# A change to a kernel

A Trainium2 kernel in raw Bass. Each change is traced through the code before it is run; then its result is given, and at the end why.

## The inputs

From the reference program:

~~~python
D_MODEL = 2048
BATCH = 1
SEQ = 512
DEPTH = 1
DEC_BATCH = 1
DEC_SEQ = 256
PAST_LEN = 128
ATTN_HEADS = 16
ATTN_HEAD_DIM = 128
ATTN_WIDTH = ATTN_HEADS * ATTN_HEAD_DIM
DILATED_PATTERNS = ((128, 1), (512, 4), (2048, 16))
N_BUCKETS = 32
BUCKET_MAX_DIST = 1024
SSM_HEADS = 32
SSM_HEAD_DIM = 64
SSM_WIDTH = SSM_HEADS * SSM_HEAD_DIM
SSM_GROUPS = 4
SSM_HEADS_PER_GROUP = SSM_HEADS // SSM_GROUPS
SSM_STATE = 128
CONV_WIDTH = 5
CHUNK = 128
CONV_CH = SSM_WIDTH + 2 * SSM_GROUPS * SSM_STATE
MIX_WIDTH = ATTN_WIDTH + SSM_WIDTH
IN_COLS = 4 * ATTN_WIDTH + SSM_WIDTH + CONV_CH + 2 * SSM_HEADS
EPS = 1e-6
kernel_name = "hybrid_dilated_attn_ssd_encoder"
_drawn_inputs = setup_inputs
def setup_inputs(seed: int = 0) -> dict:
    key = jax.random.key(seed)
    ks = jax.random.split(key, 16)
    f32 = jnp.float32
    dt0 = jnp.exp(jax.random.uniform(ks[8], (DEPTH, SSM_HEADS), f32) * (math.log(0.1) - math.log(0.001))
                  + math.log(0.001))
    dt1 = jnp.exp(jax.random.uniform(ks[9], (DEPTH, SSM_HEADS), f32) * (math.log(0.1) - math.log(0.001))
                  + math.log(0.001))
    return {
        "x_prompt": jax.random.normal(ks[0], (BATCH, SEQ, D_MODEL), f32),
        "x_sample": jax.random.normal(ks[1], (DEC_BATCH, DEC_SEQ, D_MODEL), f32),
        "pre_norm_g": 1.0 + 0.1 * jax.random.normal(ks[2], (DEPTH, D_MODEL), f32),
        "w_in": jax.random.normal(ks[3], (DEPTH, D_MODEL, IN_COLS), f32) * D_MODEL ** -0.5,
        "rel_bias_table": 0.5 * jax.random.normal(ks[4], (N_BUCKETS, ATTN_HEADS), f32),
        "attn_norm_g": 1.0 + 0.1 * jax.random.normal(ks[5], (DEPTH, ATTN_WIDTH), f32),
        "conv_w": jax.random.normal(ks[6], (DEPTH, CONV_WIDTH, CONV_CH), f32) * CONV_WIDTH ** -0.5,
        "conv_b": 0.02 * jax.random.normal(ks[7], (DEPTH, CONV_CH), f32),
        "dt_bias_fwd": dt0 + jnp.log(-jnp.expm1(-dt0)),
        "dt_bias_bwd": dt1 + jnp.log(-jnp.expm1(-dt1)),
        "a_log_fwd": jnp.log(jax.random.uniform(ks[10], (DEPTH, SSM_HEADS), f32, 1.0, 16.0)),
        "a_log_bwd": jnp.log(jax.random.uniform(ks[11], (DEPTH, SSM_HEADS), f32, 1.0, 16.0)),
        "d_skip": 1.0 + 0.1 * jax.random.normal(ks[12], (DEPTH, SSM_HEADS), f32),
        "ssm_norm_g": 1.0 + 0.1 * jax.random.normal(ks[13], (DEPTH, SSM_WIDTH), f32),
        "w_out": jax.random.normal(ks[14], (DEPTH, MIX_WIDTH, D_MODEL), f32) * MIX_WIDTH ** -0.5,
        "post_norm_g": 1.0 + 0.1 * jax.random.normal(ks[15], (DEPTH, D_MODEL), f32),
    }
def setup_inputs(seed=0):
    import zlib
    import numpy as np
    out = dict(_drawn_inputs(seed))
    spreads = {}
    factors = {'conv_b': 2.956}
    for name, (base, spread) in spreads.items():
        noise = np.random.default_rng([zlib.crc32(name.encode()), seed]).standard_normal(out[name].shape)
        drawn = base * np.exp(spread * noise) if base else spread * noise
        out[name] = __import__('jax').numpy.asarray(drawn.astype(out[name].dtype))
    for name, factor in factors.items():
        out[name] = (out[name] * factor).astype(out[name].dtype)
    return out
~~~

## The kernel

This version passes the check below. Parts that the changes do not touch are left out, as marked.

~~~python
import math
from contextlib import ExitStack
import numpy as np
import concourse.bass as bass
from concourse import mybir
P = 128
D_MODEL = 2048
SEQ, DEC_SEQ = 512, 256
T = SEQ + DEC_SEQ
HEADS, HEAD_DIM = 16, 128
WINDOWS = ((128, 1), (512, 4), (2048, 16))
N_BUCKETS, BUCKET_MAX_DIST = 32, 1024
# ... lines 13 to 21 left out
HALF_T = T // 2
# ... lines 23 to 34 left out
ZX_V, ZX_ZA, ZX_ZS, ZX_XS, ZX_Q = 0, 16, 32, 48, 64
# ... lines 36 to 42 left out
PAIR_KINDS = {
    "vq": (P, (COL_V + WIN * P, COL_Q), ((ZX_V + WIN) * P, ZX_Q * P)),
    "v": (2 * P, tuple(COL_V + (WIN + n - 1) * P for n in range(2)), tuple((ZX_V + WIN + n - 1) * P for n in range(2))),
# ... lines 46 to 59 left out
SBUF_AT = 1152
# ... lines 61 to 104 left out
    rel = np.arange(BROW) - (SEQ - 1)
    count = sum(((rel % dil == 0) & (np.abs(rel) <= win // 2)).astype(np.int64) for win, dil in WINDOWS)
    hot = np.zeros((N_BUCKETS + 1, BROW), np.float32)
    hot[t5_bucket(rel), np.arange(BROW)] = 1.0
    hot[N_BUCKETS] = np.where(count > 0, np.log(np.maximum(count, 1)), NEG)
    return sq, hot
def encoder(nc, x_prompt, x_sample, pre_g, w_in, rel_table, attn_g, conv_w, conv_b, dtb_f, dtb_b,
            alog_f, alog_b, d_skip, ssm_g, w_out, post_g, squares, hots,
            zx_scr, y12_scr, t_scr, u_scr, brow_scr, strip_scr, loc_scr, er_scr, cb_scr, y_prompt, y_sample):
    f32, f32r = mybir.dt.float32, mybir.dt.float32r
    ALU, ACT, AX = mybir.AluOpType, mybir.ActivationFunctionType, mybir.AxisListType
    ds = bass.ds
    ctx = ExitStack()
    with ctx:
        place = [SBUF_AT]
        def sb(name, shape, dt=f32):
            n = 4
            for d in shape[1:]:
                n *= d
            place[0] += n
            return nc.alloc_sbuf_tensor_at(name, shape, dt, offset=place[0] - n)
        def sem(name):
            return ctx.enter_context(nc.semaphore(name))
        h_hi = sb("h_hi", [P, KT * T], f32r)
        h_lo_at = place[0]
        h_lo = sb("h_lo", [P, KT * T], f32r)
        h_lo_f = nc.alloc_sbuf_tensor_at("h_lo_f", [P, KT * T], f32, offset=h_lo_at)
        w_raw = sb("w_raw", [P, NCH, KC * P])
        w_hi = sb("w_hi", [P, NCH, KC * P], f32r)
        w_lo = sb("w_lo", [P, NCH, KC * P], f32r)
# ... lines 135 to 140 stand in the diff
        conv_cols = sb("conv_cols", [P, CONV_W * 24])
        vec_cols = sb("vec_cols", [P, 72])
        convb_cols, pre_cols, mix_cols = vec_cols[:, 0:24], vec_cols[:, 24:40], vec_cols[:, 40:72]
        skip_cols = sb("skip_cols", [P, SSM_TILES])
        loc_ssum = sb("loc_ssum", [P, 2 * TT * 64])
        loc_cols = loc_ssum[:, 0:TT * 64]
        coef = sb("coef", [P, PAIRS * 32])
        osq_sum = sb("osq_sum", [P, T])
        cur = sb("cur", [P, 128])
        tap_cur, bias_cur = cur[:, 0:5], cur[:, 5:6]
        mx, nmx, lsum, rinv = (cur[:, 84 + 6 * i:90 + 6 * i] for i in range(4))
        ssq, rx = cur[:, 108:114], cur[:, 114:120]
        stage_at = place[0]
        stage = sb("stage", [P, STAGE])
        T_LO, T_HI = (0, 3072, 7560), (10632, 16776, 13704)
        t_lo, t_hi = ([nc.alloc_sbuf_tensor_at(f"t{r + 1}_{n}", [P, HT], f32r, offset=stage_at + 4 * at)
                       for r, at in enumerate(ats)] for n, ats in (("lo", T_LO), ("hi", T_HI)))
        w_flat = w_raw[:, :, :].rearrange("p a b -> p (a b)")
        raw_a, raw_b, raw_c, raw_d, raw_e = (
            stage[:, 6144:6144 + HW], raw_qk[:, 0:HW], raw_qk[:, HW:2 * HW], raw_qk[:, 2 * HW:3 * HW],
            w_flat[:, 0:HW])
        c1_buf, c2_buf = w_flat[:, HW:HW + T], osq_sum[:, :]
        win_buf = (osq_sum[:, :], raw_qk[:, HW:HW + T])
        at = [0]
        def carve(n):
            at[0] += n
            assert at[0] <= STAGE
            return stage[:, at[0] - n:at[0]]
        XW = T + 8
        xs_raw = carve(XW)
        vT, v_tok, za, xsT, zs = (carve(T) for _ in range(5))
        strip = carve(STRIP)
        probs = carve(4 * SEQ)
        probs_s = carve(2 * DEC_SEQ)
        pT = carve(4 * SEQ)
        pT_s = carve(2 * DEC_SEQ)
        sqT = carve(XW)
        decay = carve(4 * T)
        er = carve(2 * T)
        x_tok = carve(T)
        cb = carve(PAIRS * P + 2 * T)
        conv = sqT
# ... lines 183 to 188 stand in the diff
        pT_hi, pTs_hi = part_at("pT_hi", 4 * SEQ, PT_AT), part_at("pTs_hi", 2 * DEC_SEQ, PT_AT + 4 * SEQ)
        oT, ytmp, ytmp_s, y = probs[:, 0:T], probs[:, T:2 * T], probs[:, 2 * T:2 * T + DEC_SEQ], xsT
        x_rows = [stage[:, t * D_MODEL:(t + 1) * D_MODEL] for t in range(TT)]
        x_junk = stage[:, TT * D_MODEL:(TT + 1) * D_MODEL]
        s0 = (TT + 1) * D_MODEL
        par_a, par_b = stage[0:120, s0:s0 + P], stage[0:72, s0 + P:s0 + 2 * P]
        table = stage[0:33, s0 + 2 * P:s0 + 2 * P + 16]
        hot = stage[0:33, s0 + 512:s0 + 512 + BROW]
        brow = stage[0:16, s0 + 2048:s0 + 2048 + BROW]
        bc_raw = [decay[:, 0:XW], decay[:, XW:2 * XW]]
        bc_conv = [decay[:, 2 * XW:3 * XW], er[:, 0:XW]]
        X_TOK = at[0] - (PAIRS * P + 2 * T) - T
        BC_LO = (stage_at + 4 * 6144, stage_at + 4 * X_TOK)
        BC_HI = (qk_at, qk_at + 4 * 2 * HW)
        bcT = [stage[:, 6144:6144 + T], x_tok]
        bcT_lo, bcT_hi = ([nc.alloc_sbuf_tensor_at(f"bcT_{n}{q}", [P, T], f32r, offset=ats[q])
                           for q in range(2)] for n, ats in (("lo", BC_LO), ("hi", BC_HI)))
        BC_PASSES = ((bcT_hi[0], bcT_hi[1]), (bcT_hi[0], bcT_lo[1]), (bcT_lo[0], bcT_hi[1]))
        dtT = pT[0:64, 0:T]
        W6 = TT * 64
        dx, du, dz, dz2, dp = (pT[:, T:T + W6], pT[:, T + W6:T + 2 * W6], pT[:, T + 2 * W6:T + 3 * W6],
                               probs_s[:, 0:W6], pT_s[:, 0:W6])
        dt_nat, log_dt = du, dz
        by_head = lambda t: t.rearrange("p (q d h c) -> p d c q h", q=16, d=2, h=2, c=TT)
        by_chunk = lambda t: t.rearrange("p (c d q h) -> p d c q h", c=TT, d=2, q=16, h=2)
        coef4 = coef[:, :].rearrange("p (q r h) -> p r q h", q=16, r=PAIRS, h=2)
        dtb_row, a_row = sqT[:, 0:64], sqT[:, 64:128]
        skip_row = sqT[:, 128 + W6:128 + W6 + 32]
        loc_rows = x_tok[0:64, :]
        er_rows = xsT[0:64, 0:T]
        adt = sqT[:, 128:128 + W6]
        MG = GRP * T
        m_hi = [h_hi[:, i * MG:(i + 1) * MG] for i in range(2)]
        m_lo = [h_lo[:, i * MG:(i + 1) * MG] for i in range(2)]
# ... lines 223 to 238 left out
        s_tmp = nc.alloc_sbuf_tensor_at("s_tmp", [P, MG], f32, offset=SBUF_AT)
        s_sum = [s_tmp[:, i * AW:(i + 1) * AW].rearrange("p (k t) -> p k t", k=GRP) for i in range(2)]
        u_buf = (raw_qk[:, 0:MG], stage[:, TT * D_MODEL + 2 * WG:TT * D_MODEL + 2 * WG + MG], h_lo_f[:, 0:MG])
        U_OF = ((0, 1), (0, 2), (0, 1))
        u_tokens = lambda n, th: u_buf[n].rearrange("p (k t) -> p k t", k=GRP)[:, :, th * HALF_T:(th + 1) * HALF_T]
        w2_first = w_raw[:, :, :].rearrange("p a b -> p (a b)")
        w2_second = w2_first
        w2_first = stage[:, 0:WG]
        u_first = [raw_qk[:, k * T:(k + 1) * T] for k in range(GRP)]
        usq = w2_second[:, 0:T]
        diag_att = w2_second[:, T:2 * T]
        diag_ssm = (w2_second[:, 2 * T:2 * T + HALF_T], stage[:, TT * D_MODEL + 2 * WG + MG:TT * D_MODEL + 2 * WG + MG + HALF_T])
        r_att_row = osq_sum[:, :]
        usq_first = (strip[:, 0:T], zs)
        ssum = loc_ssum[:, :]
        g_row = w_raw[:, :, :].rearrange("p a b -> p (a b)")
        x_back = [stage[:, TT * D_MODEL + i * D_MODEL:TT * D_MODEL + (i + 1) * D_MODEL] for i in (2, 0, 1)]
        XB = len(x_back)
        fin_junk = loc_ssum[:, 0:NBW]
        r_cur = coef[:, 0:3 * TT].rearrange("p (a t) -> p a t", a=3)
        fin = coef[:, 3 * TT:(NB + 7) * TT].rearrange("p (a t) -> p a t", t=TT)
        fin_parts, fin_sum, fin_mean, fin_rms = fin[:, 0:NB + 1, :], fin[:, NB + 1, :], fin[:, NB + 2, :], fin[:, NB + 3, :]
        STAT_FIRST, STAT_ATT, STAT_SECOND, STAT_THIRD, STAT_LAST = range(5)
        r_of = lambda j: r_cur[:, min(j, 2), :]
        r_plain = lambda s: r_of(STAT_ATT if s else STAT_FIRST)
        ps = ctx.enter_context(nc.psum_tensor("ps", [P, 8, 512], f32))
        x_in = [sem(f"x_in{t}") for t in range(TT)]
        small_in, hot_in, brow_out = sem("small_in"), sem("hot_in"), sem("brow_out")
        strip_out = sem("strip_out")
        row_in = sem("row_in")
        x_squared, x_ms, x_root, x_rinv, x_scaled = (sem(n) for n in (
            "x_squared", "x_ms", "x_root", "x_rinv", "x_scaled"))
        cols_ready, cols_read, brow_ready, brow_read = (sem(n) for n in (
# ... lines 272 to 277 stand in the diff
        raw_in = [sem(f"raw_in_{n}") for n in "abcd"]
        wsum_done, half_done, snap_done, comb_done, c21_done = (sem(n) for n in (
            "wsum_done", "half_done", "snap_done", "comb_done", "c21_done"))
        c1_out, c2_out, win_out = sem("c1_out"), sem("c2_out"), [sem(f"win_out{i}") for i in range(2)]
        y12_out, y12_in, y12_back = sem("y12_out"), sem("y12_in"), sem("y12_back")
        t_sum, t_hi_done, t_lo_done = sem("t_sum"), sem("t_hi_done"), sem("t_lo_done")
        v_in, xs_in, za_in, zs_in, z_silu = (sem(n) for n in ("v_in", "xs_in", "za_in", "zs_in", "z_silu"))
        qk_hi_done = sem("qk_hi_done")
        tile_done, tile_out = sem("tile_done"), sem("tile_out")
        q0_in, q0_out = sem("q0_in"), sem("q0_out")
        pads = sem("pads")
        bc_conved, bc_silu, bc_hi_done, bc_lo_done, pcb_ready, pcb_read, cb_stored = (sem(n) for n in (
            "bc_conved", "bc_silu", "bc_hi_done", "bc_lo_done", "pcb_ready", "pcb_read", "cb_stored"))
        dt_log, dt_out, dtt_ready, dt_exp_arg, dt_exp, a_exp, adt_ready = (sem(n) for n in (
            "dt_log", "dt_out", "dtt_ready", "dt_exp_arg", "dt_exp", "a_exp", "adt_ready"))
        cum_ready, loc_read, rows_read, coef_exp, coef_done = (sem(n) for n in (
            "cum_ready", "loc_read", "rows_read", "coef_exp", "coef_done"))
        rows_stored = sem("rows_stored")
        strip_in, decay_in, er_in, cb_in = sem("strip_in"), sem("decay_in"), sem("er_in"), sem("cb_in")
        scores_ready, sscores_ready, pt_ready, pts_ready, pv_ready, vt_ready = (sem(n) for n in (
            "scores_ready", "sscores_ready", "pt_ready", "pts_ready", "pv_ready", "vt_ready"))
        biased, negmax, probs_exp, normed, pt_out, pt_lo_done, pts_out, pts_lo_done, v_lo_done = (sem(n) for n in (
            "biased", "negmax", "probs_exp", "normed", "pt_out", "pt_lo_done", "pts_out", "pts_lo_done", "v_lo_done"))
        o_out, o_sq, att_gated, ua_stored, vt_out = (sem(n) for n in (
            "o_out", "o_sq", "att_gated", "ua_stored", "vt_out"))
        conved, xs_silu, xt_ready, xt_out, xsc_done, decay_arg, decay_exp, wmat_done = (sem(n) for n in (
            "conved", "xs_silu", "xt_ready", "xt_out", "xsc_done", "decay_arg", "decay_exp", "wmat_done"))
        off_ready, off_read, diag_ready, diag_read, y_gated, ys_stored = (sem(n) for n in (
            "off_ready", "off_read", "diag_ready", "diag_read", "y_gated", "ys_stored"))
        dve_seq = sem("dve_seq")
# ... lines 308 to 587 left out
        def _(pe):
            pe.wait_ge(small_in, 16 * 6)
            nc.tensor.transpose(ps[:, 7, 0:120], par_a, ident[0:120, 0:120])
            nc.tensor.transpose(ps[:, 7, 128:200], par_b, ident[0:72, 0:72]).then_inc(cols_ready, 1)
# ... lines 592 to 605 left out
            for half in range(2):
                for k in range(KT):
# ... lines 608 to 610 left out
                    for q in range(3):
# ... lines 612 to 614 left out
                        last = nc.tensor.transpose(ps[:, 2 + n % TURN, q * P:(q + 1) * P],
                                                   x_rows[t][:, k * P:(k + 1) * P], ident)
# ... lines 617 to 694 left out
            def dt_transposes():
                pe.wait_ge(dt_out, 1)
                pe.wait_ge(brow_read, 2)
                for c in range(TT):
                    last = nc.tensor.transpose(ps[:, 5, c * 64:(c + 1) * 64], dtT[:, c * P:(c + 1) * P],
                                               ident[0:64, 0:64])
# ... lines 701 to 727 left out
                last.then_inc(cum_ready, 1)
            biases_by_distance()
            bc_tiles(0, None)
            with pe.Fori(0, SSM_GROUPS - 1) as g:
                bc_tiles(g + 1, g)
            QK_PASSES = ((q_hi, k_hi), (q_hi, k_lo), (q_lo, k_hi))
            def slot(s, a, i):
                if a is not None and s == 0:
                    pe.wait_ge(tile_out, tile_of(a, K) + 1)
                    if isinstance(a, int) and a == 0:
                        pe.wait_ge(q0_out, 1)
                    pe.wait_ge(v_lo_done, 2 * a + 2)
                    if not isinstance(a, int) or a > 0:
                        pe.wait_ge(diag_read, a)
                    for t in range(PCH):
                        for n, (q, k) in enumerate(QK_PASSES):
                            last = nc.tensor.matmul(ps[:, 4 + t, :], q[:, t * P:(t + 1) * P], k[:, 0:SEQ],
                                                    start=(n == 0), stop=(n == 2))
                        last.then_inc(scores_ready, 1)
                if a is not None and s == 1:
                    pe.wait_ge(biased, 6 * a + 1)
                    for t in range(2):
                        for n, (q, k) in enumerate(QK_PASSES):
                            last = nc.tensor.matmul(ps[:, 4, t * DEC_SEQ:(t + 1) * DEC_SEQ],
                                                    q[:, SEQ + t * P:SEQ + (t + 1) * P], k[:, SEQ:T],
                                                    start=(n == 0), stop=(n == 2))
                    last.then_inc(sscores_ready, 1)
                if a is not None and s == 2:
                    pe.wait_ge(normed, 6 * a + 4)
                    pe.wait_ge(biased, 6 * a + 6)
                    for b in range(PCH):
                        for t in range(PCH):
                            last = nc.tensor.transpose(ps[:, 4 + b, t * P:(t + 1) * P],
                                                       probs[:, t * SEQ + b * P:t * SEQ + (b + 1) * P], ident)
                        last.then_inc(pt_ready, 1)
                if a is not None and s == 3:
                    pe.wait_ge(normed, 6 * a + 6)
                    pe.wait_ge(pt_lo_done, 4 * a + 1)
                    for b in range(2):
                        for t in range(2):
                            o = b * DEC_SEQ
                            last = nc.tensor.transpose(
                                ps[:, 4, o + t * P:o + (t + 1) * P],
                                probs_s[:, t * DEC_SEQ + b * P:t * DEC_SEQ + (b + 1) * P], ident)
                    last.then_inc(pts_ready, 1)
                if a is not None and s == 3:
                    pe.wait_ge(pt_lo_done, 4 * a + 4)
                    for b in range(PCH):
                        for n, (v, p) in enumerate(((v_hi, pT_hi), (v_hi, pT_lo), (v_lo, pT_hi))):
                            last = nc.tensor.matmul(ps[:, 5, :], v[:, b * P:(b + 1) * P], p[:, b * SEQ:(b + 1) * SEQ],
                                                    start=(b == 0 and n == 0), stop=(b == PCH - 1 and n == 2))
                    last.then_inc(pv_ready, 1)
                if a is not None and s == 4:
                    pe.wait_ge(pts_lo_done, a + 1)
                    for b in range(2):
                        for n, (v, p) in enumerate(((v_hi, pTs_hi), (v_hi, pTs_lo), (v_lo, pTs_hi))):
                            last = nc.tensor.matmul(ps[:, 6, 0:DEC_SEQ], v[:, SEQ + b * P:SEQ + (b + 1) * P],
                                                    p[:, b * DEC_SEQ:(b + 1) * DEC_SEQ],
                                                    start=(b == 0 and n == 0), stop=(b == 1 and n == 2))
                    last.then_inc(pv_ready, 1)
                if a is not None and s == 4:
                    pe.wait_ge(xs_silu, a + 1)
                    for half, bank in ((0, 7), (1, 4)):
                        for q in range(3):
                            c = 3 * half + q
                            last = nc.tensor.transpose(ps[:, bank, q * P:(q + 1) * P],
                                                       xsT[:, c * P:(c + 1) * P], ident)
                        last.then_inc(xt_ready, 1)
                if a is not None and s == 6:
                    pe.wait_ge(o_out, 2 * a + 2)
                    pe.wait_ge(xsc_done, a + 1)
                    pe.wait_ge(cb_in, 16 * (a // 4) + 16)
                    if i is not None:
                        pe.wait_ge(v_lo_done, 2 * i + 2)
                    for sample in (False, True):
                        for d, lc, sc0, n, pair0 in RUNS:
                            if (lc >= PCH) != sample:
                                continue
                            b, o = (7, lc - PCH) if sample else ((6, lc) if d == 0 else (5, lc + 1))
                            for q in range(n):
                                pr = pair0 + q
                                last = nc.tensor.matmul(ps[:, b, o * P:(o + 1) * P], xsc[:, pr * P:(pr + 1) * P],
                                                        cb[:, pr * P:(pr + 1) * P], start=(q == 0),
                                                        stop=(q == n - 1))
                        last.then_inc(off_ready, 1)
                if a is not None and s == 7:
                    pe.wait_ge(off_read, 2 * a + 1)
                    pe.wait_ge(wmat_done, a + 1)
                    for c in range(TT):
                        b, o = (5, c) if c < PCH else (6, c - PCH)
                        for h in range(2):
                            last = nc.tensor.matmul(
                                ps[64 * h:64 * h + 64, b, o * P:(o + 1) * P],
                                x_tok[:, c * P + 64 * h:c * P + 64 * h + 64],
                                decay[:, h * T + c * P:h * T + (c + 1) * P], start=True, stop=True)
                        if c in (PCH - 1, TT - 1):
# ... lines 824 to 836 stand in the diff
                gemm_half(win_chunk(NCH * j), PRO_TILES + j, (1 + j) % 2, half,
                          (lambda: cb_sample(SSM_GROUPS - 1)) if s == 3 else None)
                if s == 2:
                    cb_prompt(SSM_GROUPS - 1)
            def block_half(p, pp, n, bank, hh, hl, start, last):
                pe.wait_ge(w_lo_done, half_of(p, n) + 1)
                for kk in range(KC):
                    k = (n % 2) * KC + kk
                    w_h, w_l = (w[:, n_slot(n, pp), kk * P:(kk + 1) * P] for w in (w_hi, w_lo))
                    for q, (w, h) in enumerate(((w_h, hh), (w_h, hl), (w_l, hh))):
                        ins = nc.tensor.matmul(ps[:, bank, 0:HALF_T], w, h(k),
                                               start=(start and kk == 0 and q == 0), stop=(last and kk == KC - 1 and q == 2),
                                               skip_group_check=True)
                ins.then_inc(half_done, 1)
            def of_h(t, kh, th):
                return lambda k: t[:, (kh * HK + k) * T + th * HALF_T:(kh * HK + k) * T + (th + 1) * HALF_T]
            def of_t(t, r):
                return lambda k: t[r][:, k * HALF_T:(k + 1) * HALF_T]
            def block_product(p, pp, q, b, right, start, t_lo=()):
                hh, hl = right
                for half in range(2):
                    n = 2 * q + half
                    if t_lo:
                        pe.wait_ge(t_lo_done, t_lo[half])
                    block_half(p, pp, n, bank_of(pp, b), hh, hl, start and half == 0, half == 1)
            y11, y21, y22 = ((of_h(h_hi, *kt), of_h(h_lo, *kt)) for kt in ((0, 0), (1, 0), (1, 1)))
            t1, t3 = ((of_t(t_hi, r), of_t(t_lo, r)) for r in (0, 2))
            t2, t4 = (of_t(t_hi, 1), of_h(h_lo, 0, 1)), (of_h(h_hi, 0, 1), of_t(t_lo, 1))
            def pair(p, pp):
                first = isinstance(p, int) and p == 0
# ... lines 867 to 905 left out
            def part(par, slot, bank, t, at=0, n=NBW):
                for k in range(GRP):
                    for p, (m, w) in enumerate(((m_hi, w2_hi), (m_hi, w2_lo), (m_lo, w2_hi))):
                        last = nc.tensor.matmul(
                            ps[:, bank, 0:n], m[par][:, k * T + t * P:k * T + (t + 1) * P],
# ... lines 911 to 913 left out
            def sums_of_squares(j):
# ... lines 915 to 926 left out
                bank, at = (6, 0) if j == STAT_FIRST else (7, HALF_T)
                for t in range(TT):
                    last = nc.tensor.matmul(ps[:, bank, at + t:at + t + 1], src[:, t * P:(t + 1) * P], ones[:, 0:1],
# ... lines 930 to 953 left out
            def block_unit(step, p, i):
# ... lines 955 to 958 left out
                bank = i if chained else 6 + i % 2
# ... lines 960 to 973 left out
                for k in range(GRP):
# ... lines 975 to 981 left out
                    for q, (m, w) in enumerate(((m_h, w_h), (m_h, w_l), (m_l, w_h))):
                        last = nc.tensor.matmul(ps[:, bank, :], m, w, skip_group_check=True,
# ... lines 984 to 1036 left out
        def _(act):
# ... lines 1038 to 1183 left out
                    act.dma_start(er[64 * h:64 * h + 64, :].rearrange("p (d n) -> p d n", d=2)[:, :, P:T],
                                  er_scr.rearrange("(d h) t -> d (h t)", d=2)[:, (2 * a + h) * T + P:(2 * a + h + 1) * T]
                                  .partition_broadcast(64)).then_inc(er_in, 16)
                if a % 4 == 0:
                    act.dma_start(cb, cb_scr[a // 4 * P:(a // 4 + 1) * P, :]).then_inc(cb_in, 16)
            def load_strip(i):
                act.wait_ge(strip_out, 64 * (i // 2) + 64)
                act.dma_start(strip, strip_scr[i * P:(i + 1) * P, :]).then_inc(strip_in, 16)
            def load_zx(dst, base, i, done):
                act.dma_start(dst, zx_scr[(i + base) * P:(i + base + 1) * P, :]).then_inc(done, 16)
            def load_xs(i):
                row = (i + ZX_XS) * P
                act.dma_start(xs_raw[:, 2:2 + SEQ], zx_scr[row:row + P, 0:SEQ]).then_inc(xs_in, 16)
                act.dma_start(xs_raw[:, 6 + SEQ:6 + T], zx_scr[row:row + P, SEQ:T]).then_inc(xs_in, 16)
            def square_first(k):
                if k == 1:
                    act.wait_ge(u_first_in, 16)
                    act.wait_ge(biased, 6 * HEADS)
                    act.wait_ge(y_gated, HEADS - 1)
                if k == 3:
                    act.wait_ge(usq_added, 2)
                nc.scalar.activation(usq_first[(k + 1) % 2], u_first[k], ACT.Square).then_inc(usq_done, 1)
            def store_att(a):
                act.wait_ge(att_gated, a + 1)
                act.dma_start(u_scr[a * P:(a + 1) * P, :], oT).then_inc(ua_stored, 16)
            def store_y(a):
                act.wait_ge(y_gated, a + 1)
                act.dma_start(u_scr[(a + HEADS) * P:(a + HEADS + 1) * P, :], y).then_inc(ys_stored, 16)
            def step(s, a, i, ip=0):
# ... lines 1213 to 1219 stand in the diff
                    load_zx(zs, ZX_ZS, 0, zs_in)
                    load_decays(0)
                if a is not None and s == 0:
                    act.wait_ge(negmax, 2 * a + 1)
                    for t in range(PCH):
                        nc.scalar.activation(probs[:, t * SEQ:(t + 1) * SEQ], probs[:, t * SEQ:(t + 1) * SEQ], ACT.Exp,
                                             bias=nmx[:, t:t + 1], accum_out=lsum[:, t:t + 1]).then_inc(probs_exp, 1)
                    if a > 0:
                        store_y(a - 1)
                        load_decays(a)
                        if i is not None:
                            load_zx(zs, ZX_ZS, a, zs_in)
                if a is not None and s == 1:
                    act.wait_ge(negmax, 2 * a + 2)
                    if i is not None:
                        load_strip(i)
                    for t in range(2):
                        nc.scalar.activation(probs_s[:, t * DEC_SEQ:(t + 1) * DEC_SEQ],
                                             probs_s[:, t * DEC_SEQ:(t + 1) * DEC_SEQ], ACT.Exp,
                                             bias=nmx[:, PCH + t:PCH + t + 1],
                                             accum_out=lsum[:, PCH + t:PCH + t + 1]).then_inc(probs_exp, 1)
                if a is not None and s == 2:
                    for b in range(PCH):
                        act.wait_ge(pt_ready, 4 * a + b + 1)
                        nc.scalar.activation(pT_hi[:, b * SEQ:(b + 1) * SEQ], ps[:, 4 + b, :], ACT.Copy
                                             ).then_inc(pt_out, 1)
                if a is None and s == 5:
                    act.wait_ge(q0_in, 16)
                    nc.scalar.activation(q_hi[:, :], raw_qk[:, T:2 * T], ACT.Copy, scale=Q_SCALE).then_inc(qk_hi_done, 1)
                if a is not None and i is not None and s == 3:
                    tile_ready(tile_of(i, Q))
                    act.wait_ge(sscores_ready, a + 1)
                    tile_hi(parity_of(ip, Q), q_hi, Q_SCALE)
                if a is not None and s == 3:
                    act.wait_ge(pts_ready, a + 1)
                    nc.scalar.activation(pTs_hi[:, :], ps[:, 4, :], ACT.Copy).then_inc(pts_out, 1)
                    if i is None:
                        square_first(1)
                        square_first(2)
                    silu_of_xs(a)
                    if i is not None:
                        load_xs(i)
                        silu_of_gates(a)
                    else:
                        tile_ready(tile_of(HEADS, 0))
                        tile_into(tile_of(HEADS, 0), parity_of(0, 0), za, ACT.Silu)
                    act.wait_ge(pv_ready, 2 * a + 1)
                    nc.scalar.activation(oT[:, 0:SEQ], ps[:, 5, :], ACT.Copy).then_inc(o_out, 1)
                    exp_of_decays(a)
                if a is not None and s == 4:
# ... lines 1270 to 1276 stand in the diff
                        nc.scalar.activation(x_tok[:, half * HALF_T:(half + 1) * HALF_T], ps[:, bank, 0:HALF_T],
                                             ACT.Copy).then_inc(xt_out, 1)
                    act.wait_ge(o_out, 2 * a + 2)
                    act.wait_ge(xs_silu, a + 1)
                    nc.scalar.activation(sqT[:, 0:T], oT, ACT.Square).then_inc(o_sq, 1)
                if i is not None and s == v_step(i):
                    for half, bank in ((0, 5), (1, 6)):
                        act.wait_ge(vt_ready, 2 * i + half + 1)
                        nc.scalar.activation(v_hi[:, half * HALF_T:(half + 1) * HALF_T], ps[:, bank, 0:HALF_T],
                                             ACT.Copy).then_inc(vt_out, 1)
                    if i + 2 < HEADS:
                        for part in range(2):
                            make_strips(i // 2 * 2 + 2, 2 * (i % 2) + part)
                if a is not None and s == 5:
                    store_att(a)
                    if i is not None and i + 1 < HEADS:
                        load_zx(za, ZX_ZA, i, za_in)
                if i is not None and s == 7:
                    tile_ready(tile_of(i, K))
                    tile_hi(parity_of(ip, K), k_hi, 1.0)
            def t_hi_of(n, dst, src):
                act.wait_ge(t_sum, n)
                nc.scalar.activation(dst, src, ACT.Copy).then_inc(t_hi_done, 1)
            def half_hi(p, pp, n):
                src = (raw_a, raw_e, raw_a, raw_c, raw_b, raw_c, raw_d)[n // 2][:, (n % 2) * KC * P:(n % 2 + 1) * KC * P]
                if n // 2 in (0, 3, 6):
                    act.wait_ge(raw_in[{0: 0, 3: 2, 6: 3}[n // 2]], 16 * p + 16)
                else:
                    act.wait_ge(wsum_done, 4 * p + {1: 1, 2: 3, 4: 2, 5: 4}[n // 2])
                if isinstance(p, int) and HP * p + n < NCH:
# ... lines 1307 to 1438 left out
            def diagonals(j, n, halves):
# ... lines 1440 to 1444 left out
                for t in range(TT):
                    at = t % (TT // 2) * P
                    last = nc.scalar.activation(halves[t // (TT // 2)][:, at:at + P], ident, ACT.Copy,
# ... lines 1448 to 1530 left out
        def _(dve):
# ... lines 1532 to 1537 left out
            def copy(dst, src):
                return nc.vector.tensor_copy(dst, src)
# ... lines 1540 to 1558 left out
            copy(conv_cols[:, :], ps[:, 7, 0:120]).then_inc(cols_read, 1)
            copy(vec_cols[:, :], ps[:, 7, 128:200]).then_inc(cols_read, 1)
# ... lines 1561 to 1575 left out
            def biases_out():
                for n in range(2):
                    dve.wait_ge(brow_ready, n + 1)
                    copy(brow[:, n * 512:(n + 1) * 512], ps[0:16, 4 + n, :]).then_inc(brow_read, 1)
# ... lines 1580 to 1597 left out
            def bc_conv_step(g):
                taps = conv_cols[:, :].rearrange("p (k t) -> p k t", k=CONV_W)
                for q in range(2):
                    tile = 2 * g + q
                    ct = 16 + 4 * q + g
                    did(copy(tap_cur, taps[:, :, ds(ct, 1)].rearrange("p k t -> p (k t)")))
                    did(copy(bias_cur, convb_cols[:, ds(ct, 1)]))
# ... lines 1605 to 1613 left out
            def cb_out(g, sample):
                own = cb[:, PAIRS * P:].rearrange("p (d c n) -> p d c n", d=2, c=TT)
                for bank in ((4,) if sample else (4, 5, 6, 7)):
                    dve.wait_ge(pcb_ready, 5 * g + (5 if sample else bank - 3))
                    srcs = (PCH, PCH + 1) if sample else (bank - 4,)
                    for sc in srcs:
                        base = (sc - PCH) * DEC_SEQ if sample else 0
                        first = PCH if sample else 0
                        for d in range(2):
                            o = base + (sc - first) * P
                            last = nc.vector.tensor_tensor(own[:, d, sc, :], ps[:, bank, o:o + P], tri_incl[d],
                                                           ALU.mult)
                        for d, lc, sc0, n, pair0 in RUNS:
                            if sc0 <= sc < sc0 + n:
                                pr, o = pair0 + sc - sc0, base + (lc - first) * P
                                last = copy(cb[:, pr * P:(pr + 1) * P], ps[:, bank, o:o + P])
# ... lines 1630 to 1663 left out
            def locs_and_coefs():
# ... lines 1665 to 1673 left out
                for h in range(2):
                    part = slice(64 * h, 64 * h + 64)
                    did(copy(skip_cols[part, :], skip_row[part, :].rearrange("p (t h) -> p h t", h=2)[:, h, :]))
# ... lines 1677 to 1768 left out
            def step(s, a, i, ip=0):
# ... lines 1770 to 1783 left out
                if i is not None and s == v_step(i):
                    for half, bank in ((0, 5), (1, 6)):
                        part = slice(half * HALF_T, (half + 1) * HALF_T)
                        dve.wait_ge(vt_out, 2 * i + half + 1)
                        nc.vector.tensor_tensor(v_lo[:, part], ps[:, bank, 0:HALF_T], v_hi[:, part].bitcast(f32), ALU.subtract
# ... lines 1789 to 1791 left out
                if s == 0:
# ... lines 1793 to 1795 left out
                    for t in range(PCH):
                        o = SEQ - P - t * P
                        dve.wait_ge(scores_ready, PCH * a + t + 1)
                        nc.vector.tensor_tensor_reduce(
                            out=probs[:, t * SEQ:(t + 1) * SEQ], in0=ps[:, 4 + t, :], in1=strip[:, o:o + SEQ],
# ... lines 1801 to 1805 left out
                if s == 1:
# ... lines 1807 to 1809 left out
                    for t in range(PCH):
                        nc.vector.tensor_scalar(probs[:, t * SEQ:(t + 1) * SEQ], probs[:, t * SEQ:(t + 1) * SEQ],
# ... lines 1812 to 1964 left out
                        halves(12)
                halves(13)
            def pair(p, pp):
                for n in range(HP):
                    if n == 2:
                        wsum_e(p)
                        wsum_b(p)
                    if n == 3:
                        wsum_a(p)
                    if n == 8:
                        wsum_c(p)
                    half_lo(p, pp, n)
                    if n == 0:
                        combine(p - 1, 1 - pp, 2, 12, 3, c1_buf[:, HALF_T:T])
                    if n == 10:
                        combine(p, pp, 1, 8, 1, c1_buf[:, 0:HALF_T])
                    if n == 12:
                        combine(p, pp, 0, 10, 2, c2_buf[:, HALF_T:T])
            first_pair()
            pair(1, 1)
            with dve.Fori(1, NP // 2) as g:
                pair(2 * g, 0)
                pair(2 * g + 1, 1)
            split_lo(chunk_of(0, NCH + 0), 0)
            combine(NP - 1, LAST_PP, 2, 12, 3, c1_buf[:, HALF_T:T])
            split_lo(chunk_of(0, NCH + 1), 1)
            dve.wait_ge(half_done, HTOT)
            dve.wait_ge(y12_in, 32)
            copy(h_block(h_lo, 0, 1), stage[:, T_LO[0]:T_LO[0] + HT].rearrange("p (k t) -> p k t", t=HALF_T)
# ... lines 1994 to 1999 stand in the diff
            nc.vector.memset(xs_raw[:, 6 + T:8 + T], 0.0).then_inc(pads, 1)
            dve.wait_ge(c2_out, 16 * NP)
            did(nc.vector.memset(osq_sum[:, :], 0.0))
            def iteration(i, ip, a):
                for s in range(NCH if a is None else 0, IT_CHUNKS):
                    m = s + NCH
                    if s <= 1:
                        step(s, a, i, ip)
                    split_lo(chunk_of(i, m), m % NCH)
                    if s > 1:
                        step(s, a, i, ip)
            iteration(0, 0, None)
            for i in range(1, HEADS):
                iteration(i, i % 2, i - 1)
            def w2_split(u):
                dve.wait_ge(w2_hi_done, u)
                nc.vector.tensor_tensor(w2_lo[w2_slot(u)], w2_raw[u % 2] if u >= 2 else w2_second,
                                        w2_hi[w2_slot(u)].bitcast(f32),
                                        ALU.subtract).then_inc(w2_lo_done, 1)
            def split_first_parts(k):
                dve.wait_ge(w2_piece_hi, k + 1)
                nc.vector.tensor_tensor(w2_lo[0][:, k * NBW:(k + 1) * NBW], w2_first[:, k * NBW:(k + 1) * NBW],
                                        w2_hi[0][:, k * NBW:(k + 1) * NBW].bitcast(f32), ALU.subtract
                                        ).then_inc(w2_piece_lo, 1)
                dve.wait_ge(m_hi_done, k + 1)
                kt = STEP_GROUPS[0] * GRP + k
                nc.vector.scalar_tensor_tensor(
                    m_lo[0][:, k * T:(k + 1) * T], u_first[k], mix_cols[:, kt:kt + 1],
                    m_hi[0][:, k * T:(k + 1) * T].bitcast(f32), ALU.mult, ALU.subtract).then_inc(m_lo_done, 1)
# ... lines 2029 to 2061 left out
            def mean_and_root(j):
# ... lines 2063 to 2065 left out
                bank, at = (6, 0) if j == STAT_FIRST else (7, HALF_T)
                nc.vector.tensor_scalar(r_of(j), ps[:, bank, at:at + TT], 1.0 / (D_MODEL if j == STAT_ATT else GRP * P), EPS,
# ... lines 2068 to 2108 left out
            def add_unit(step, p, i):
                n = (step * PHASES + p) * PHASE_UNITS + i
                nbp, t = divmod(i, TT // 2)
                bank = i if p % 2 == 0 else 6 + i % 2
# ... lines 2113 to 2117 left out
                for th, nh, turned in PHASE_OUT[p]:
                    o = (t + th * (TT // 2)) * D_MODEL + nh * HALF_N + nbp * NBW
                    ins = nc.vector.tensor_tensor(acc[:, o:o + NBW], acc[:, o:o + NBW], ps[:, bank, :],
# ... lines 2121 to 2252 left out
~~~

## The check

Each version is built for the chip and then run in the instruction-level simulator with its race detector on. The run must end, and the outputs must be finite and agree with the reference within bounds. A version can fail by a data race, a semaphore race, a deadlock, NaN or inf, wrong values, a read of memory that it has not written, or a refusal by the build. The simulator fills memory that was never written with NaN and refuses most reads of bytes that still belong to an earlier tile.

## Change 1, to the kernel above

~~~diff
--- before.py
+++ after.py
@@ -135,6 +135,7 @@
         qk_at = place[0]
         q_hi, q_lo, k_hi, k_lo = (sb(n, [P, T], f32r) for n in ("q_hi", "q_lo", "k_hi", "k_lo"))
         raw_qk = nc.alloc_sbuf_tensor_at("raw_qk", [P, 4 * T], f32, offset=qk_at)
+        sq_at = place[0]
         sq_c = sb("sq_c", [P, 6 * P])
         ident, tri_f, tri_b, stri_f, stri_b, ones = (sq_c[:, i * P:(i + 1) * P] for i in range(6))
         tri_incl, tri_strict = (tri_f, tri_b), (stri_f, stri_b)
@@ -183,6 +184,8 @@
         xsc = pT[:, 0:PAIRS * P]
         part_at = lambda name, n, at: nc.alloc_sbuf_tensor_at(name, [P, n], f32r, offset=stage_at + 4 * at)
         v_lo, v_hi = part_at("v_lo", T, XW), part_at("v_hi", T, XW + T)
+        vT_r = part_at("vT_r", T, XW)
+        ident_r = nc.alloc_sbuf_tensor_at("ident_r", [P, P], f32r, offset=sq_at + 4 * P)
         PROBS_AT = XW + 5 * T + STRIP
         pT_lo, pTs_lo = part_at("pT_lo", 4 * SEQ, PROBS_AT), part_at("pTs_lo", 2 * DEC_SEQ, PROBS_AT + 4 * SEQ)
         PT_AT = PROBS_AT + 4 * SEQ + 2 * DEC_SEQ
@@ -272,6 +275,7 @@
             "cols_ready", "cols_read", "brow_ready", "brow_read"))
         table_ones = sem("table_ones")
         w_zeroed = sem("w_zeroed")
+        ident_ready = sem("ident_ready")
         xt_done, h_hi_done, h_lo_done = sem("xt_done"), sem("h_hi_done"), sem("h_lo_done")
         w_in_s = [sem(f"w_in{c}") for c in range(NCH)]
         w_hi_done, w_lo_done, w_used = sem("w_hi_done"), sem("w_lo_done"), sem("w_used")
@@ -824,13 +828,15 @@
                             last.then_inc(diag_ready, 1)
                 if i is not None and s == v_step(i):
                     pe.wait_ge(v_in, 16 * i + 16)
+                    if a is None:
+                        pe.wait_ge(ident_ready, 1)
                     if a is not None:
                         pe.wait_ge(o_out, 2 * a + 2)
                     for half, bank in ((0, 5), (1, 6)):
                         for q in range(3):
                             c = 3 * half + q
-                            last = nc.tensor.transpose(ps[:, bank, q * P:(q + 1) * P],
-                                                       vT[:, c * P:(c + 1) * P], ident)
+                            last = nc.tensor.transpose(ps[:, bank, q * P:(q + 1) * P].bitcast(f32r),
+                                                       vT_r[:, c * P:(c + 1) * P], ident_r[:, :])
                         last.then_inc(vt_ready, 1)
             for s in range(2 * WIN):
                 j, half = divmod(s, 2)
@@ -1213,7 +1219,7 @@
                 if a is None and s == 0:
                     act.wait_ge(pads, 3)
                     act.dma_start(raw_qk[:, T:2 * T], zx_scr[ZX_Q * P:(ZX_Q + 1) * P, :]).then_inc(q0_in, 16)
-                    load_zx(vT, ZX_V, 0, v_in)
+                    load_zx(vT_r[:, :].bitcast(f32), ZX_V, 0, v_in)
                     load_xs(0)
                     load_strip(0)
                     load_zx(za, ZX_ZA, 0, za_in)
@@ -1270,7 +1276,7 @@
                     act.wait_ge(pv_ready, 2 * a + 2)
                     nc.scalar.activation(oT[:, SEQ:T], ps[:, 6, 0:DEC_SEQ], ACT.Copy).then_inc(o_out, 1)
                     if i is not None:
-                        load_zx(vT, ZX_V, i, v_in)
+                        load_zx(vT_r[:, :].bitcast(f32), ZX_V, i, v_in)
                 if a is not None and s == 4:
                     for half, bank in ((0, 7), (1, 4)):
                         act.wait_ge(xt_ready, 2 * a + half + 1)
@@ -1994,6 +2000,7 @@
                  ).then_inc(y12_back, 1)
             split_lo(chunk_of(0, NCH + 2), 2)
             split_lo(chunk_of(0, NCH + 3), 3)
+            copy(ident_r[:, :], ident).then_inc(ident_ready, 1)
             dve.wait_ge(y12_back, 2)
             nc.vector.memset(xs_raw[:, 0:2], 0.0)
             nc.vector.memset(xs_raw[:, 2 + SEQ:6 + SEQ], 0.0)
~~~

### Trace

1. The diff, hunk by hunk.
- `sq_at = place[0]` records the byte address of `sq_c`.
- `vT_r`: f32r name at `stage_at + 4*XW`, T columns. `ident_r`: f32r [P, P] at `sq_at + 4*P` bytes.
- New semaphore `ident_ready`.
- PE, v step: waits `ident_ready` >= 1 when `a is None`. The six transposes now read `vT_r` and `ident_r` and write banks 5 and 6 through an f32r bitcast.
- ACT: the two `load_zx` calls for v write `vT_r[:, :].bitcast(f32)`.
- DVE: `copy(ident_r[:, :], ident).then_inc(ident_ready, 1)` after `split_lo(chunk_of(0, NCH + 3), 3)`, before the `y12_back` wait.

2. Addresses. `ident_r` starts 512 bytes into `sq_c`, which is column 128. `ident, tri_f, tri_b, stri_f, stri_b, ones` are slices of 128 columns, so `ident_r` covers columns 128 to 255, exactly `tri_f`. `ident` (0 to 127) and `ones` (640 to 767) stay intact, so the copy's source and destination are disjoint. `carve(XW)` makes `xs_raw` columns 0 to 775 of `stage` and the next T are `vT`: 776 to 1543. `vT_r` covers the same bytes. No memory is added.

3. Does something read `tri_f` after it becomes an identity? The printed reader is `cb_out`, with `tri_incl[d]` for the `own` blocks. Its last group is fed by PE's `cb_prompt(SSM_GROUPS - 1)` at s = 2 and `cb_sample(SSM_GROUPS - 1)` at s = 3 of the window loop, before PE's pairs. The triangular factor goes into `own`, and the later step 6 takes `cb` from DRAM through `cb_in`, so the printed later path does not use the triangle. The building of `decay` and its weights stands in left-out lines. No printed line after the copy names `tri_f`, `tri_incl` or `tri_strict`; `diagonals` uses `ident` and the column sums use `ones`. Nothing printed reads the lost triangle.

4. Are earlier reads of `tri_f` ordered before the overwrite? DVE passes `dve.wait_ge(half_done, HTOT)` before the copy. `half_done` is raised by matmuls of the block products, which PE issues after the cumulative and cb matmuls; the Trainium skill states that matmuls complete in program order. PE reads are therefore over. Reads by DVE's own `cb_out` come before the `w_lo_done` increments that PE waits for in `block_half` ahead of raising `half_done`, so DVE's wait for `half_done` covers them too.

5. Does PE read a finished `ident_r`? The increment sits on the copy itself, and PE waits for 1 at i = 0, a = None. Later trips i = 1 to 15 come after it on PE's queue. One increment and one waiter on a fresh semaphore leave no ambiguous count. ACT waits `pads` 3; for its last increment DVE has already issued the copy. The copy depends on `split_lo` inputs and `half_done`, both earlier requirements, and never on a v transpose. No cycle forms.

6. Is `ident` intact for the copy? It reads `ident` columns 0 to 127, loaded at the start and used by PE from `small_in` on. 0.0 and 1.0 survive a rounding to f32r exactly. Nothing printed writes those columns.

7. Who writes `vT_r` before the read? For i = 0, ACT step 0 loads row block `ZX_V` and adds 16 to `v_in`; PE waits 16*0+16 = 16. For i = 7, the load at a = 6, s = 4 follows ACT's `pv_ready` 2*6+2 = 14; PE waits 16*7+16 = 128, the eighth load. For i = 15, PE waits 256, the sixteenth. One v load is issued per head, so each threshold is a complete count.

8. Does reuse of these bytes race? `v_lo` lies on the same bytes. DVE writes its half 0 after `vt_out` 2i+1, which follows `vt_ready` 2i+1, hence after the half 0 transposes. Half 1 reads columns 384 to 767 and is disjoint from `v_lo` half 0. The next load follows `pv_ready` 2a+2, raised by the last matmul that reads `v_lo`. Same bytes, same waits as under the old name.

9. Are the DMA operands legal? ACT issues through HWDGE. The Trainium skill's DMA page says a float32r destination always casts and that a cast is SWDGE only. Both new calls bitcast the destination to f32, so source and destination are f32 and no cast is asked for.

10. Are the transposes legal? Input, identity and output are all f32r, agreeing with the PSUM page: a transpose writes the input dtype uncast. 4-byte elements, 128 columns, starts at q*512 bytes, within one bank. `ident_r` has an f32r writer. `vT_r` is written only as f32, unrounded, and then consumed as f32r. Does the builder demand a rounded producer for it? The Trainium skill does not say. The printed code shows f32r matmul operands written by converting engine instructions, so this is the open point, for the build as well as for values.

11. Values, if the build accepts. The kernel splits v into `v_hi` and `v_lo`, which implies f32r keeps fewer bits in a product. A transpose passes its input uncast, so PSUM should hold the original fp32 word. ACT then reads `ps` as f32 and rounds to `v_hi`, and DVE subtracts to get `v_lo`. If the pass-through is exact, both parts match the old ones. If the read rounded v, `v_lo` would be zero and the error small but finite.

12. PSUM banks. Banks 5 and 6 are written under the same `o_out` 2a+2 wait for a not None, and read by ACT then DVE with unchanged waits. The f32r bitcast changes no address or extent.

13. Weighing. Ordering, counts and addresses close. The overwritten triangle has no later printed reader, and its earlier PE readers are closed by `half_done` at `HTOT`. The riskiest new access is the f32r transpose of `vT_r` loaded as raw f32; its data arrival is closed by `pe.wait_ge(v_in, 16 * i + 16)` and its values by the uncast transpose rule. The remaining doubt is a builder refusal of unrounded f32r input, then a rounding of v. The forecast is a pass, with moderate confidence.

Verdict before the run: it passes the check (chance of passing: 66 in 100).

### Result

The version passed the check. It also gave the right result on a Trainium2 chip.

## Why change 1 passed

A near version read memory that it had not written, or went out of bounds:

~~~text
RuntimeError: Attempt to read data for sbuf tensor ident_r_61 (id: 18) accessed memory that's potentially conflicting with
  - sq_c_60 (line 125, 
~~~

From that version to this one:

~~~diff
--- before.py
+++ after.py
@@ -136,8 +136,8 @@
         q_hi, q_lo, k_hi, k_lo = (sb(n, [P, T], f32r) for n in ("q_hi", "q_lo", "k_hi", "k_lo"))
         raw_qk = nc.alloc_sbuf_tensor_at("raw_qk", [P, 4 * T], f32, offset=qk_at)
+        sq_at = place[0]
         sq_c = sb("sq_c", [P, 6 * P])
         ident, tri_f, tri_b, stri_f, stri_b, ones = (sq_c[:, i * P:(i + 1) * P] for i in range(6))
         tri_incl, tri_strict = (tri_f, tri_b), (stri_f, stri_b)
-        ident_r = nc.alloc_sbuf_tensor_at("ident_r", [P, P], f32r, offset=place[0] - 4 * 6 * P)
         conv_cols = sb("conv_cols", [P, CONV_W * 24])
         vec_cols = sb("vec_cols", [P, 72])
@@ -185,9 +185,10 @@
         part_at = lambda name, n, at: nc.alloc_sbuf_tensor_at(name, [P, n], f32r, offset=stage_at + 4 * at)
         v_lo, v_hi = part_at("v_lo", T, XW), part_at("v_hi", T, XW + T)
+        vT_r = part_at("vT_r", T, XW)
+        ident_r = nc.alloc_sbuf_tensor_at("ident_r", [P, P], f32r, offset=sq_at + 4 * P)
         PROBS_AT = XW + 5 * T + STRIP
         pT_lo, pTs_lo = part_at("pT_lo", 4 * SEQ, PROBS_AT), part_at("pTs_lo", 2 * DEC_SEQ, PROBS_AT + 4 * SEQ)
         PT_AT = PROBS_AT + 4 * SEQ + 2 * DEC_SEQ
         pT_hi, pTs_hi = part_at("pT_hi", 4 * SEQ, PT_AT), part_at("pTs_hi", 2 * DEC_SEQ, PT_AT + 4 * SEQ)
-        probs_r = part_at("probs_r", 4 * SEQ, PROBS_AT)
         oT, ytmp, ytmp_s, y = probs[:, 0:T], probs[:, T:2 * T], probs[:, 2 * T:2 * T + DEC_SEQ], xsT
         x_rows = [stage[:, t * D_MODEL:(t + 1) * D_MODEL] for t in range(TT)]
@@ -275,4 +276,5 @@
         table_ones = sem("table_ones")
         w_zeroed = sem("w_zeroed")
+        ident_ready = sem("ident_ready")
         xt_done, h_hi_done, h_lo_done = sem("xt_done"), sem("h_hi_done"), sem("h_lo_done")
         w_in_s = [sem(f"w_in{c}") for c in range(NCH)]
@@ -760,6 +762,6 @@
                     for b in range(PCH):
                         for t in range(PCH):
-                            last = nc.tensor.transpose(ps[:, 4 + b, t * P:(t + 1) * P].bitcast(f32r),
-                                                       probs_r[:, t * SEQ + b * P:t * SEQ + (b + 1) * P], ident_r[:, :])
+                            last = nc.tensor.transpose(ps[:, 4 + b, t * P:(t + 1) * P],
+                                                       probs[:, t * SEQ + b * P:t * SEQ + (b + 1) * P], ident)
                         last.then_inc(pt_ready, 1)
                 if a is not None and s == 3:
@@ -827,4 +829,6 @@
                 if i is not None and s == v_step(i):
                     pe.wait_ge(v_in, 16 * i + 16)
+                    if a is None:
+                        pe.wait_ge(ident_ready, 1)
                     if a is not None:
                         pe.wait_ge(o_out, 2 * a + 2)
@@ -832,6 +836,6 @@
                         for q in range(3):
                             c = 3 * half + q
-                            last = nc.tensor.transpose(ps[:, bank, q * P:(q + 1) * P],
-                                                       vT[:, c * P:(c + 1) * P], ident)
+                            last = nc.tensor.transpose(ps[:, bank, q * P:(q + 1) * P].bitcast(f32r),
+                                                       vT_r[:, c * P:(c + 1) * P], ident_r[:, :])
                         last.then_inc(vt_ready, 1)
             for s in range(2 * WIN):
@@ -1216,5 +1220,5 @@
                     act.wait_ge(pads, 3)
                     act.dma_start(raw_qk[:, T:2 * T], zx_scr[ZX_Q * P:(ZX_Q + 1) * P, :]).then_inc(q0_in, 16)
-                    load_zx(vT, ZX_V, 0, v_in)
+                    load_zx(vT_r[:, :].bitcast(f32), ZX_V, 0, v_in)
                     load_xs(0)
                     load_strip(0)
@@ -1273,5 +1277,5 @@
                     nc.scalar.activation(oT[:, SEQ:T], ps[:, 6, 0:DEC_SEQ], ACT.Copy).then_inc(o_out, 1)
                     if i is not None:
-                        load_zx(vT, ZX_V, i, v_in)
+                        load_zx(vT_r[:, :].bitcast(f32), ZX_V, i, v_in)
                 if a is not None and s == 4:
                     for half, bank in ((0, 7), (1, 4)):
@@ -1997,4 +2001,5 @@
             split_lo(chunk_of(0, NCH + 2), 2)
             split_lo(chunk_of(0, NCH + 3), 3)
+            copy(ident_r[:, :], ident).then_inc(ident_ready, 1)
             dve.wait_ge(y12_back, 2)
             nc.vector.memset(xs_raw[:, 0:2], 0.0)
~~~

The easiest break was a second name over bytes that another name owns. The near version put `ident_r` at `place[0] - 4 * 6 * P`, the start of `sq_c`, and no line wrote under the name `ident_r`. Its message refuses a read of `ident_r_61` because the memory is potentially conflicting with `sq_c_60`. The rule comes from the message: most reads, under one name, of bytes last written under another are refused.

The passing version puts `ident_r` at `sq_at + 4 * P`, over `tri_f`, and fills it with `copy(ident_r[:, :], ident).then_inc(ident_ready, 1)`. PE waits `pe.wait_ge(ident_ready, 1)` before its first v transpose. The source, columns 0 to 127 of `sq_c`, stays under its own name.

For v, both loads write `vT_r[:, :].bitcast(f32)`, so the bytes belong to `vT_r`, and `pe.wait_ge(v_in, 16 * i + 16)` orders them. The near version's `probs_r` likewise has no printed writer; its read is gone, and the message does not reach it. Overwriting `tri_f` is safe on the printed lines: `dve.wait_ge(half_done, HTOT)` precedes the copy, and no later printed line reads it.

The trace in hindsight. The forecast was right. Steps 5 and 7 decided it: `ident_r` has a writer under its own name and a wait before the read, and `vT_r` has a wait before the read.
Step 3 holds in "before PE's pairs": PE's `for s in range(2 * WIN)` runs before `block_half` and `pair` are defined, so their calls can only come later. Step 4 holds for the cb matmuls by the same order, but it goes beyond the printed lines for the cumulative matmuls and for the calls of `cb_out`, whose call sites are left out, as is the value of `HTOT`.
Step 8 is incomplete: it says "same waits as under the old name" without asking whether the name change between `v_lo` and `vT_r` is accepted; the run settles that it is.
The result settles step 10's doubt: the build took f32r transposes of a DMA-loaded, bitcast operand. Step 11's doubt is settled only to the check's bounds; exactness was not measured.

To carry over. When a change adds a second typed name over occupied SBUF bytes, check that some instruction writes them under that name and is waited on before the first read, and that nothing later reads the overwritten contents under the old name.
